# A change to a kernel

A Trainium2 kernel in Tile. Each change is traced through the code before it is run; then its result is given, and at the end why.

## The inputs

From the reference program:

~~~python
D_MODEL = 1024
BATCH = 1
SEQ = 512
DEPTH = 1
HEAD_DIM = 64
FOX_HEADS = 4
FOX_W = FOX_HEADS * HEAD_DIM
CONV_W = 256
CONV_K = 3
MLSTM_HEADS = 4
MLSTM_W = MLSTM_HEADS * HEAD_DIM
MLSTM_CHUNK = 64
SWA_Q_HEADS = 8
SWA_KV_HEADS = 2
SWA_W = SWA_Q_HEADS * HEAD_DIM
SWA_KV_W = SWA_KV_HEADS * HEAD_DIM
WINDOW = 128
Q_BLOCK = 128
REL_BUCKETS = 32
REL_MAX_DIST = 128
N_BRANCH = 4
D_FF = -(-8 * D_MODEL // (3 * 256)) * 256
EPS = 1e-6
SPLIT_SIZES = (FOX_W, FOX_W, FOX_W, FOX_HEADS,
               CONV_W, CONV_W, CONV_W,
               MLSTM_W, MLSTM_W, MLSTM_W, MLSTM_HEADS, MLSTM_HEADS, MLSTM_W,
               SWA_W, SWA_KV_W, SWA_KV_W,
               N_BRANCH * D_MODEL)
IN_COLS = sum(SPLIT_SIZES)
kernel_name = 'hybrid_fox_conv_mlstm_swa_block'
_drawn_inputs = setup_inputs
def setup_inputs(seed: int = 0) -> dict:
    key = jax.random.key(seed)
    ks = jax.random.split(key, 24)
    def nrm(k, shape, scale):
        return jax.random.normal(k, shape, jnp.float32) * scale
    return {
        'x': nrm(ks[0], (BATCH, SEQ, D_MODEL), 1.0),
        'rel_bias': nrm(ks[1], (REL_BUCKETS, SWA_Q_HEADS), 0.5),
        'attn_norm': 1.0 + nrm(ks[2], (DEPTH, D_MODEL), 0.05),
        'w_in': nrm(ks[3], (DEPTH, D_MODEL, IN_COLS), D_MODEL ** -0.5),
        'fox_f_bias': 3.0 + nrm(ks[4], (DEPTH, FOX_HEADS), 1.0),
        'fox_q_gain': 1.0 + nrm(ks[5], (DEPTH, HEAD_DIM), 0.05),
        'fox_k_gain': 1.0 + nrm(ks[6], (DEPTH, HEAD_DIM), 0.05),
        'conv_w': nrm(ks[7], (DEPTH, CONV_K, CONV_W), CONV_K ** -0.5),
        'mlstm_i_bias': nrm(ks[8], (DEPTH, MLSTM_HEADS), 0.1),
        'mlstm_f_bias': 4.0 + nrm(ks[9], (DEPTH, MLSTM_HEADS), 1.0),
        'mlstm_h_gain': 1.0 + nrm(ks[10], (DEPTH, MLSTM_W), 0.05),
        'swa_q_gain': 1.0 + nrm(ks[11], (DEPTH, HEAD_DIM), 0.05),
        'swa_k_gain': 1.0 + nrm(ks[12], (DEPTH, HEAD_DIM), 0.05),
        'swa_sinks': nrm(ks[13], (DEPTH, SWA_Q_HEADS), 1.0),
        'w_fox_out': nrm(ks[14], (DEPTH, FOX_W, D_MODEL), FOX_W ** -0.5),
        'w_conv_out': nrm(ks[15], (DEPTH, CONV_W, D_MODEL), CONV_W ** -0.5),
        'w_mlstm_out': nrm(ks[16], (DEPTH, MLSTM_W, D_MODEL), MLSTM_W ** -0.5),
        'w_swa_out': nrm(ks[17], (DEPTH, SWA_W, D_MODEL), SWA_W ** -0.5),
        'w_merge_out': nrm(ks[18], (DEPTH, D_MODEL, D_MODEL), D_MODEL ** -0.5),
        'ffn_norm': 1.0 + nrm(ks[19], (DEPTH, D_MODEL), 0.05),
        'w_gate': nrm(ks[20], (DEPTH, D_MODEL, D_FF), D_MODEL ** -0.5),
        'w_up': nrm(ks[21], (DEPTH, D_MODEL, D_FF), D_MODEL ** -0.5),
        'w_down': nrm(ks[22], (DEPTH, D_FF, D_MODEL), D_FF ** -0.5),
    }
def setup_inputs(seed=0):
    import zlib
    import numpy as np
    out = dict(_drawn_inputs(seed))
    spreads = {}
    factors = {'fox_q_gain': 7.141,
     'fox_k_gain': 7.031,
     'mlstm_i_bias': 64.0,
     'mlstm_h_gain': 4.112,
     'swa_q_gain': 8.0,
     'swa_k_gain': 8.0,
     'swa_sinks': 200.0,
     'rel_bias': 3.178}
    for name, (base, spread) in spreads.items():
        noise = np.random.default_rng([zlib.crc32(name.encode()), seed]).standard_normal(out[name].shape)
        drawn = base * np.exp(spread * noise) if base else spread * noise
        out[name] = __import__('jax').numpy.asarray(drawn.astype(out[name].dtype))
    for name, factor in factors.items():
        out[name] = (out[name] * factor).astype(out[name].dtype)
    return out
~~~

## The kernel

This version passes the check below.

~~~python
from contextlib import ExitStack
import concourse.bass as bass
import concourse.tile as tile
from concourse import mybir
from concourse.masks import make_identity
from concourse._compat import with_exitstack
F32 = mybir.dt.float32
F32R = mybir.dt.float32r
BF16 = mybir.dt.bfloat16
AF = mybir.ActivationFunctionType
ALU = mybir.AluOpType
PSUM = bass.MemoryType.PSUM
DRAM = bass.MemoryType.DRAM
P = 128
D = 1024
NT = 512
NB = NT // P
KO = D // P
HD = 64
DFF = 2816
FB = DFF // P
EPS = 1e-6
NEG = -1.0e30
BIG = 3.0e38
LW = 384
FOX_H, ML_H, SWA_H, SWA_KV = 4, 4, 8, 2
NV = 396
MG0, FF0, DN0 = 65, 73, 117
MG_ORDER = (0, 4, 1, 5, 2, 6, 3, 7)
PARTS = ("PPPWWW", "WWWWWW", "WWWWW", "WWWWW")
C_AN, C_FN, C_FQ, C_FK, C_SQ, C_SK, C_HG, C_CW, C_GB = 0, 8, 16, 17, 18, 19, 20, 22, 28
N_COL = 29
TUNE = {
    "n_s": 55, "n_wk": 11, "w_raw": 6, "w_buf": 4, "w_ahead": 4, "mm": 4,
    "norm_lag": 18, "fox_p": 5, "fox_t": 4, "fox_v": 6, "swa_p": 10, "swa_t": 3, "swa_v": 5, "swa_d": 0,
    "ml_p": 4, "ml_v": 3, "ml_n": 8, "warm": 10, "xn_0": 14, "xn_p": 6,
}
@with_exitstack
def kernel_body(
    ctx: ExitStack,
    tc: tile.TileContext,
    xT: bass.AP,
    cols: bass.AP,
    sinks: bass.AP,
    rel_bias: bass.AP,
    onehot: bass.AP,
    w_tok: bass.AP,
    w_str: bass.AP,
    outT: bass.AP,
):
    nc = tc.nc
    const = ctx.enter_context(tc.tile_pool(name="const", bufs=1))
    big = ctx.enter_context(tc.tile_pool(name="big", bufs=1))
    psum = ctx.enter_context(tc.tile_pool(name="psum", bufs=1, space=PSUM))
    dram = ctx.enter_context(tc.tile_pool(name="dram", bufs=1, space=DRAM))
    N_S, N_WK = TUNE["n_s"], TUNE["n_wk"]
    W_RAW, W_BUF, W_AHEAD = TUNE["w_raw"], TUNE["w_buf"], TUNE["w_ahead"]
    def s_tile(name, dt=F32):
        return big.tile([P, NT], dt, tag="s", name=name, bufs=N_S)
    def wk(name, dt=F32):
        return big.tile([P, NT], dt, tag="wk", name=name, bufs=N_WK)
    def ps_mm(name):
        return psum.tile([P, NT], F32, tag="mm", name=name, bufs=TUNE["mm"])
    def ps_at(name):
        return psum.tile([P, NT], F32, tag="at", name=name, bufs=8 - TUNE["mm"])
    def small(name, n):
        return big.tile([P, n], F32, tag=f"sm{n}", name=name, bufs=4)
    nc.scalar.preload_act_table_set("natural_log_exp_and_others")
    col = const.tile([P, N_COL], F32, name="col")
    xc, wr = [], []
    for ko in range(KO):
        xc.append(wk(f"xc{ko}"))
        nc.sync.dma_start(xc[ko], xT[ko * P:(ko + 1) * P, :])
        if ko % 2 == 0:
            wr.append(big.tile([P, 2 * NV], F32, tag="wraw", name=f"wnr{ko}", bufs=W_RAW))
            if ko == 0:
                nc.sync.dma_start(col, cols)
                nc.sync.dma_start(wr[0][:, 0:NV], w_tok[0, :, 0:NV])
                nc.sync.dma_start(wr[0][:, NV:], w_tok[0, :, NV:])
            else:
                nc.sync.dma_start(wr[-1], w_tok[ko // 2])
    ident = const.tile([P, P], F32, name="ident")
    make_identity(nc, ident)
    ident_bf = const.tile([P, P], BF16, name="ident_bf")
    nc.gpsimd.tensor_copy(ident_bf, ident)
    ones = const.tile([P, 2], F32, name="ones")
    nc.gpsimd.memset(ones, 1.0)
    ones_r = const.tile([P, P], F32R, name="ones_r")
    nc.gpsimd.memset(ones_r.bitcast(F32), 1.0)
    blk = const.tile([P, P], F32R, name="blk")
    nc.gpsimd.memset(blk.bitcast(F32), 0.0)
    nc.gpsimd.memset(blk.bitcast(F32)[0:HD, 0:HD], 1.0)
    nc.gpsimd.memset(blk.bitcast(F32)[HD:P, HD:P], 1.0)
    mask_f = const.tile([P, P], F32, name="mask_f")
    nc.gpsimd.memset(mask_f, 0.0)
    nc.gpsimd.affine_select(
        out=mask_f, in_=mask_f, pattern=[[-1, P]], compare_op=ALU.is_ge,
        fill=NEG, base=0, channel_multiplier=1,
    )
    mask_bf = const.tile([P, P], BF16, name="mask_bf")
    nc.gpsimd.tensor_copy(mask_bf, mask_f)
    qgain = const.tile([P, 2], F32, name="qgain")
    nc.gpsimd.tensor_scalar(qgain[:, 0:1], col[:, C_FQ:C_FQ + 1], HD ** -0.5, None, op0=ALU.mult)
    nc.gpsimd.tensor_scalar(qgain[:, 1:2], col[:, C_SQ:C_SQ + 1], HD ** -0.5, None, op0=ALU.mult)
    def nc_table(name):
        tc.keep_in_program_order(nc.scalar.preload_act_table_set(name))
    def mm3(out, a, b, start, stop):
        nc.tensor.matmul(out, a[0], b[0], start=start, stop=False)
        nc.tensor.matmul(out, a[0], b[1], start=False, stop=False)
        nc.tensor.matmul(out, a[1], b[0], start=False, stop=stop)
    def split(hi, lo, src):
        nc.scalar.copy(hi, src)
        nc.vector.tensor_tensor(lo, src, hi.bitcast(F32), op=ALU.subtract)
    def scaled_split(hi, lo, src, scale):
        nc.scalar.activation(hi, src, AF.Copy, scale=scale)
        nc.vector.scalar_tensor_tensor(
            lo, src, scale, hi.bitcast(F32), op0=ALU.mult, op1=ALU.subtract)
    def rsqrt(v, out, y0, t):
        nc.scalar.activation(t, v, AF.Ln)
        nc.scalar.activation(y0, t, AF.Exp, scale=-0.5)
        nc.scalar.activation(t, y0, AF.Square)
        nc.vector.scalar_tensor_tensor(t, t, -0.5, v, op0=ALU.mult, op1=ALU.mult)
        nc.vector.scalar_tensor_tensor(out, t, 1.5, y0, op0=ALU.add, op1=ALU.mult)
    loads, jobs = [], []
    stream = {"load": 0, "job": 0, "raw": {}, "ready": []}
    sums, ta = {}, {}
    def load_whole(t):
        def go(raw):
            nc.sync.dma_start(raw, w_str[t])
        return go
    def load_cols(at, n):
        def go(raw):
            done = 0
            while done < n:
                t, o = divmod(at + done, 2 * NT)
                m = min(n - done, 2 * NT - o)
                nc.sync.dma_start(raw[:, done:done + m], w_str[DN0 + t, :, o:o + m])
                done += m
        return go
    def load_b2(f):
        def go(raw):
            src = w_str[FF0 + 2 * f:FF0 + 2 * f + 2]
            ta[f] = big.tile([P, 2, NT], F32, tag="ysw", name=f"fta{f}", bufs=4)
            nc.sync.dma_start(ta[f], src[:, :, 0:NT].rearrange("i p c -> p i c"))
            nc.sync.dma_start(raw.rearrange("p (i c) -> p i c", i=2), src[:, :, NT:].rearrange("i p c -> p i c"))
            nc.gpsimd.dma_start(ta[f], src[1].rearrange("p (i c) -> p i c", i=2), accum_op=ALU.add)
        return go
    def load_b11(f):
        def go(raw):
            nc.sync.dma_start(raw[:, 0:NT], w_str[FF0 + 2 * f, :, 0:NT])
        return go
    def src_raw(i, n=2 * NT):
        return lambda: stream["raw"][i][:, 0:n]
    def src_t2(f, i):
        def go():
            raw = stream["raw"][i + 1]
            nc.vector.tensor_tensor(raw[:, NT:], ta[f][:, 0], stream["raw"][i][:, NT:], op=ALU.add)
            return raw
        return go
    def src_t4(f, i):
        def go():
            t = wk(f"ftb{f}")
            nc.vector.tensor_tensor(t, stream["raw"][i + 1][:, NT:], stream["raw"][i][:, 0:NT], op=ALU.add)
            return t
        return go
    def add_whole(t):
        jobs.append((len(loads), src_raw(len(loads)), 2))
        loads.append(load_whole(t))
    for t in list(range(MG0)) + [MG0 + d for d in MG_ORDER]:
        add_whole(t)
    f = 0
    for part in PARTS:
        f0 = f
        for kind in part:
            if kind == "P":
                add_whole(FF0 + 2 * f)
                add_whole(FF0 + 2 * f + 1)
            else:
                i = len(loads)
                loads += [load_b2(f), load_b11(f)]
                jobs += [(i, src_t2(f, i), 2), (i, lambda f=f: ta[f].rearrange("p i c -> p (i c)"), 2),
                         (i, src_raw(i), 2), (i, src_t4(f, i), 1)]
            f += 1
        for d in range(KO):
            jobs.append((len(loads), src_raw(len(loads), (f - f0) * P), 0))
            loads.append(load_cols((d * FB + f0) * P, (f - f0) * P))
    def w_split():
        i = stream["job"]
        stream["job"] = i + 1
        first, src, halves = jobs[i]
        while stream["load"] < min(first + W_RAW, len(loads)):
            n = stream["load"]
            stream["load"] = n + 1
            stream["raw"][n] = big.tile([P, 2 * NT], F32, tag="wraw", name=f"wr{n}", bufs=W_RAW)
            loads[n](stream["raw"][n])
        hi = big.tile([P, 2 * NT], F32R, tag="whi", name=f"wh{i}", bufs=W_BUF)
        lo = big.tile([P, 2 * NT], F32R, tag="wlo", name=f"wl{i}", bufs=W_BUF)
        raw = src()
        n = raw.shape[-1]
        split(hi[:, 0:n], lo[:, 0:n], raw)
        if halves == 2:
            for h in (slice(0, NT), slice(NT, 2 * NT)):
                stream["ready"].append((1, (hi[:, h], lo[:, h])))
        else:
            stream["ready"].append((2, (hi[:, 0:n], lo[:, 0:n])))
    def w_take():
        while sum(n for n, _ in stream["ready"]) <= W_AHEAD and stream["job"] < len(jobs):
            w_split()
        return stream["ready"].pop(0)[1]
    def w_blk(w, j, n=P):
        return w[0][:, j * n:(j + 1) * n], w[1][:, j * n:(j + 1) * n]
    background, deferred = [], []
    pace = {"period": 4, "count": 0, "mixed": False}
    def later(steps, fn):
        deferred.append([steps, fn])
    def bg():
        while background:
            try:
                next(background[0])
                return
            except StopIteration:
                background.pop(0)
    def tick():
        for d in deferred:
            d[0] -= 1
        due = [d for d in deferred if d[0] <= 0]
        for d in due:
            deferred.remove(d)
            d[1]()
        pace["count"] += 1
        if pace["count"] >= pace["period"] and (pace["mixed"] or not deferred):
            pace["count"] = 0
            bg()
    def flush(keep=0):
        while deferred:
            deferred.pop(0)[1]()
        while len(background) > keep:
            bg()
    warm = s_tile("warm", BF16)
    nc.vector.memset(warm, 0.0)
    pw = ps_mm("warm_ps")
    for _ in range(TUNE["warm"]):
        nc.tensor.matmul(pw, warm[:, 0:P], warm, start=True, stop=True)
    xg = []
    ssq = wk("ssq")
    ps_n = [ps_at(f"psn{t}") for t in range(NB)]
    for ko in range(KO):
        g = col[:, C_AN + ko:C_AN + ko + 1]
        if ko < 4:
            x2t = big.tile([P, 2, NT], F32R, tag="ysw", name=f"xhl{ko}", bufs=4)
            xh, xl = x2t[:, 0], x2t[:, 1]
        else:
            xh, xl = s_tile(f"xh{ko}", F32R), s_tile(f"xl{ko}", F32R)
        scaled_split(xh, xl, xc[ko], g)
        xg.append((xh, xl))
        half = slice((ko % 2) * NV, (ko % 2) * NV + NV)
        if ko % 2 == 0:
            wnh = big.tile([P, 2 * NV], F32R, tag="whi", name=f"wnh{ko}", bufs=W_BUF)
            wnl = big.tile([P, 2 * NV], F32R, tag="wlo", name=f"wnl{ko}", bufs=W_BUF)
            if ko:
                split(wnh, wnl, wr[ko // 2])
        if ko == 0:
            nc.vector.tensor_copy(wnh[:, half], wr[0][:, half])
            nc.vector.tensor_tensor(wnl[:, half], wr[0][:, half], wnh.bitcast(F32)[:, half], op=ALU.subtract)
        if ko == 1:
            split(wnh[:, half], wnl[:, half], wr[0][:, half])
        wh, wl = wnh[:, half], wnl[:, half]
        for t in range(NB):
            tb = slice(t * P, (t + 1) * P)
            mm3(ps_n[t][:, 0:NV], (xh[:, tb], xl[:, tb]), (wh, wl), ko == 0, ko == KO - 1)
        if ko == 0:
            nc.scalar.activation(ssq, xc[ko], AF.Square)
        else:
            sq = wk(f"xsq{ko}")
            nc.scalar.activation(sq, xc[ko], AF.Square)
            nc.vector.tensor_tensor(ssq, ssq, sq, op=ALU.add)
    rb_ = s_tile("r_b")
    epsv = s_tile("epsv")
    r_sq = s_tile("r_sq")
    rcol = const.tile([P, NB], F32, name="rcol")
    def norm_rows(ssq, r_out, epsv_out, tag):
        pv = (ps_mm if tag == "a" else ps_at)(f"pv_{tag}")
        h, l = wk(f"sh_{tag}", F32R), wk(f"sl_{tag}", F32R)
        nc.vector.tensor_copy(h, ssq)
        nc.vector.tensor_tensor(l, ssq, h.bitcast(F32), op=ALU.subtract)
        nc.tensor.matmul(pv, ones_r, h, start=True, stop=False)
        nc.tensor.matmul(pv, ones_r, l, start=False, stop=True)
        v = wk(f"v_{tag}")
        nc.vector.tensor_scalar(v, pv, 1.0 / D, EPS, op0=ALU.mult, op1=ALU.add)
        if epsv_out is not None:
            nc.vector.tensor_scalar(epsv_out, v, EPS, None, op0=ALU.mult)
        rsqrt(v, r_out, wk(f"y0_{tag}"), wk(f"t_{tag}"))
    pc = ps_mm("pc")
    pcv = pc[:, 0:2 * NB].rearrange("p (t c) -> p t c", c=2)
    for t in range(NB):
        nc.tensor.matmul(pcv[:, t, :], ssq[:, t * P:(t + 1) * P], ones[:, 0:2], start=True, stop=True)
    vc, yc, tcl = small("vc", 4), small("yc", 4), small("tcl", 4)
    nc.vector.tensor_scalar(vc, pcv[:, :, 0], 1.0 / D, EPS, op0=ALU.mult, op1=ALU.add)
    rsqrt(vc, rcol, yc, tcl)
    norm_rows(ssq, rb_, epsv, "a")
    nc.scalar.activation(r_sq, rb_, AF.Square)
    snk = const.tile([P, SWA_H], F32, name="snk")
    nc.sync.dma_start(snk, bass.AP(sinks.tensor, sinks.offset, [[0, P], [1, SWA_H]]))
    rb = const.tile([33, SWA_H], F32, name="rb")
    nc.gpsimd.memset(rb, NEG)
    nc.sync.dma_start(rb[0:32, :], rel_bias)
    oh = s_tile("oh")[0:33, 0:LW]
    nc.sync.dma_start(oh, onehot)
    nsnk = const.tile([P, SWA_H], F32, name="nsnk")
    nc.gpsimd.tensor_scalar(nsnk, snk, -1.0, None, op0=ALU.mult)
    vf = [s_tile(f"vf{t}", F32R) for t in range(NB)]
    vs2 = [s_tile(f"vs{i}", F32R) for i in range(2)]
    vs = [vs2[t // 2][:, (t % 2) * 256:(t % 2) * 256 + 256] for t in range(NB)]
    gc = wk("gc")
    nc.gpsimd.memset(gc[:, 0:NB * 96], 0.0)
    gcv = gc[:, 0:NB * 96].rearrange("p (t g) -> p t g", g=96)
    for t in range(NB):
        r1 = rcol[:, t:t + 1]
        for v, c0, n in ((vf[t], 0, FOX_H), (vs[t], 256, SWA_KV)):
            vv = v.rearrange("p (h u d) -> p h u d", h=n, u=2)
            src = ps_n[t][:, c0:c0 + n * HD].rearrange("p (h d) -> p h d", h=n)
            scaled_split(vv[:, :, 0, :], vv[:, :, 1, :], src, r1)
        gdst = gcv[:, t, :].rearrange("p (a b) -> p a b", b=32)[:, :, 0:4]
        nc.vector.tensor_scalar(
            gdst, ps_n[t][:, 384:396].rearrange("p (a b) -> p a b", b=4), r1, None, op0=ALU.mult)
    d_rows = dram.tile([12, NT], F32, name="d_rows")
    acol = const.tile([P, NB, 4], F32, name="acol")
    negc, negm, gexp = [], [], []
    def bcast_row(name, row, part=P):
        t = s_tile(name)
        nc.scalar.dma_start(t, bass.AP(d_rows.tensor, d_rows.offset + row * NT, [[0, P], [1, NT]]))
        return t
    def gate_rows():
        yield
        pg = ps_at("pg")
        for t in range(NB):
            nc.tensor.transpose(pg[0:96, t * P:(t + 1) * P], gcv[:, t, :], ident)
        u = wk("g_u")
        nc.vector.tensor_scalar(u[0:96], pg[0:96], col[0:96, C_GB:C_GB + 1], None, op0=ALU.add)
        yield
        a = wk("g_a")
        nc.scalar.activation(a[0:64], u[0:64], AF.Abs)
        nc.scalar.activation(a[0:64], a[0:64], AF.Exp, scale=-1.0)
        nc.scalar.activation(a[0:64], a[0:64], AF.Ln, bias=1.0)
        nc.vector.scalar_tensor_tensor(
            a[0:64], u[0:64], 0.0, a[0:64], op0=ALU.min, op1=ALU.subtract)
        on = wk("g_on")
        nc.gpsimd.memset(on[0:64], 1.0)
        c = wk("g_c")
        nc.vector.tensor_tensor_scan(c[0:64], on[0:64], a[0:64], 0.0, op0=ALU.mult, op1=ALU.add)
        nc.vector.tensor_scalar(a[0:4], c[0:4], -1.0, None, op0=ALU.mult)
        nc.scalar.dma_start(d_rows[0:4], a[0:4])
        yield
        ai = wk("g_ai")
        nc.gpsimd.memset(ai[0:64], 0.0)
        nc.vector.tensor_copy(ai[32:36], u[64:68])
        nc.vector.tensor_tensor(ai[32:36], ai[32:36], c[32:36], op=ALU.subtract)
        m = wk("g_m")
        nc.vector.tensor_tensor_scan(m[32:36], on[32:36], ai[32:36], 0.0, op0=ALU.mult, op1=ALU.max)
        nc.vector.tensor_tensor(u[32:36], c[32:36], m[32:36], op=ALU.add)
        nc.scalar.activation(u[32:36], u[32:36], AF.Exp, scale=-1.0)
        nc.scalar.dma_start(d_rows[8:12], u[32:36])
        nc.vector.tensor_scalar(m[32:36], m[32:36], -1.0, None, op0=ALU.mult)
        nc.scalar.dma_start(d_rows[4:8], m[32:36])
        yield
        pa = ps_at("pa")
        for t in range(NB):
            nc.tensor.transpose(pa[:, t * 64:(t + 1) * 64], ai[0:64, t * P:(t + 1) * P], ident[0:64, 0:64])
        nc.vector.tensor_copy(acol, pa[:, 0:256].rearrange("p (t c) -> p t c", c=64)[:, :, 32:36])
        yield
    def ml_rows():
        for hh in range(ML_H):
            negm.append(bcast_row(f"negm{hh}", 4 + hh))
        for p in range(2):
            t = s_tile(f"gexp{p}")
            for j in range(2):
                nc.scalar.dma_start(
                    t[j * HD:(j + 1) * HD],
                    bass.AP(d_rows.tensor, d_rows.offset + (8 + 2 * p + j) * NT, [[0, HD], [1, NT]]))
            gexp.append(t)
    d_line = dram.tile([SWA_H, LW], F32, name="d_line")
    biasw = []
    def swa_bias_line():
        pl = ps_at("pl")
        nc.tensor.matmul(pl[0:SWA_H, 0:LW], rb, oh, start=True, stop=True)
        ln = wk("ln")
        nc.vector.tensor_copy(ln[0:SWA_H, 0:LW], pl[0:SWA_H, 0:LW])
        nc.scalar.dma_start(d_line, ln[0:SWA_H, 0:LW])
        yield
    def swa_bias_load():
        for i in range(4):
            t = s_tile(f"bw{i}")
            nc.scalar.dma_start(
                t.rearrange("p (h k) -> p h k", h=2),
                bass.AP(d_line.tensor, d_line.offset + 2 * i * LW,
                        [[1, P], [LW, 2], [1, 256]]))
            biasw.append(t)
    xn = []
    def normed_input(ko):
        t = wk(f"xs{ko}")
        nc.sync.dma_start(t, xT[ko * P:(ko + 1) * P, :])
        nc.vector.scalar_tensor_tensor(
            t, t, col[:, C_AN + ko:C_AN + ko + 1], rb_, op0=ALU.mult, op1=ALU.mult)
        h, l = s_tile(f"xnh{ko}", F32R), s_tile(f"xnl{ko}", F32R)
        split(h, l, t)
        xn.append((h, l))
    def proj(name, moving=None):
        ps = ps_mm(name)
        mv = moving or xn
        for ko in range(KO):
            if ko % 4 == 0:
                w = w_take()
            mm3(ps, w_blk(w, ko % 4), mv[ko], ko == 0, ko == KO - 1)
            tick()
        return ps
    def rev(t):
        n = t.shape[-1]
        return bass.AP(t.tensor, t.offset + P - 1, [t.ap[0], [P, n // P], [-1, P]])
    def q_stack(name, src, scale=1.0, falling=False):
        out = []
        for j in range(2):
            own, oth = slice(j * HD, j * HD + HD), slice(HD - j * HD, P - j * HD)
            t = s_tile(f"{name}q{j}", F32R)
            if falling:
                s3 = src[own].rearrange("p (b t) -> p b t", t=P)
                hi, lo = rev(t[own]), rev(t[oth])
                nc.scalar.copy(hi, s3)
                nc.vector.tensor_tensor(lo, s3, rev(t.bitcast(F32)[own]), op=ALU.subtract)
            elif scale == 1.0:
                split(t[own], t[oth], src[own])
            else:
                scaled_split(t[own], t[oth], src[own], scale)
            out.append(t)
        return out
    def k_stack(name, src):
        out = []
        for j in range(2):
            own, oth = slice(j * HD, j * HD + HD), slice(HD - j * HD, P - j * HD)
            a, b = s_tile(f"{name}a{j}", F32R), s_tile(f"{name}b{j}", F32R)
            nc.scalar.copy(a[own], src[own])
            nc.gpsimd.dma_start(a[oth], a[own])
            nc.vector.tensor_tensor(b[own], src[own], a.bitcast(F32)[own], op=ALU.subtract)
            nc.gpsimd.dma_start(b[oth], b[own])
            out.append((a, b))
        return out
    def head_normed(name, ps, gain, eps, then, lag=None):
        qg, sq = s_tile(f"{name}g"), s_tile(f"{name}s")
        nc.scalar.activation(sq, ps, AF.Square)
        nc.scalar.activation(qg, ps, AF.Copy, scale=gain)
        s2 = sum_split(name, sq, ps)
        later(lag or TUNE["norm_lag"], lambda: head_normed_rest(name, qg, sq, s2, eps, then))
    def sum_split(name, sq, src):
        h, l = s_tile(f"{name}u", F32R), s_tile(f"{name}w", F32R)
        if src is None:
            nc.vector.tensor_copy(h, sq)
        else:
            nc.scalar.activation(h, src, AF.Square)
        nc.vector.tensor_tensor(l, sq, h.bitcast(F32), op=ALU.subtract)
        return h, l
    def head_sums(pm, s2):
        nc.tensor.matmul(pm, blk, s2[0], start=True, stop=False)
        nc.tensor.matmul(pm, blk, s2[1], start=False, stop=True)
    def head_normed_rest(name, qg, sq, s2, eps, then):
        pm = ps_at(f"{name}m")
        head_sums(pm, s2)
        v, y0 = wk(f"{name}v"), wk(f"{name}y")
        if eps is None:
            nc.vector.tensor_scalar(v, pm, 1.0 / HD, EPS, op0=ALU.mult, op1=ALU.add)
        else:
            nc.vector.scalar_tensor_tensor(v, pm, 1.0 / HD, eps, op0=ALU.mult, op1=ALU.add)
        rsqrt(v, sq, y0, sq)
        nc.vector.tensor_tensor(qg, qg, sq, op=ALU.mult)
        then(qg)
    y = {}
    def pt_split(name, src, n):
        h, l = wk(f"{name}h", F32R), wk(f"{name}l", F32R)
        split(h[:, 0:n], l[:, 0:n], src)
        return h, l
    def staged(items, *stages):
        for i in range(len(items) + max(lag for lag, _ in stages)):
            for lag, fn in reversed(stages):
                if 0 <= i - lag < len(items):
                    fn(*items[i - lag])
            yield
    def fox_attention():
        prob, trans, outs, sums = {}, {}, {}, {}
        def scores(h, qt):
            q2, (ka, kb) = fq[h // 2][h % 2], fk[h // 2][h % 2]
            n = (qt + 1) * P
            ps = ps_at(f"fs{h}_{qt}")
            qb = q2[:, qt * P:(qt + 1) * P]
            nc.tensor.matmul(ps[:, 0:n], qb, ka[:, 0:n], start=True, stop=False)
            nc.tensor.matmul(ps[:, 0:n], qb, kb[:, 0:n], start=False, stop=False)
            nc.tensor.matmul(ps[:, qt * P:n], ident_bf, mask_bf, start=False, stop=True)
            s, st = s_tile(f"fp{h}_{qt}"), small(f"fst{h}_{qt}", 4)
            nc.vector.tensor_tensor_reduce(
                out=s[:, 0:n], in0=ps[:, 0:n], in1=negc[h][:, 0:n], scale=-1.0, scalar=BIG,
                op0=ALU.add, op1=ALU.min, accum_out=st[:, 0:1])
            nc.scalar.activation(s[:, 0:n], s[:, 0:n], AF.Exp, bias=st[:, 0:1], scale=-1.0,
                                 accum_out=st[:, 1:2])
            nc.vector.reciprocal(st[:, 2:3], st[:, 1:2])
            nc.vector.tensor_scalar(s[:, 0:n], s[:, 0:n], st[:, 2:3], None, op0=ALU.mult)
            prob[h, qt] = s
        def transposes(h, b):
            c0, n = b * P, NT - b * P
            pt = ps_at(f"ft{h}_{b}")
            for qt in range(b, NB):
                nc.tensor.transpose(
                    pt[:, (qt - b) * P:(qt - b + 1) * P], prob[h, qt][:, c0:c0 + P], ident)
            trans[h, b] = pt_split(f"fx{h}_{b}", pt[:, 0:n], n)
        def values(h, b):
            p, j = h // 2, h % 2
            c0, n = b * P, NT - b * P
            if b == 0:
                outs[h] = ps_at(f"fo{h}")
                if j == 0:
                    sums[p] = wk(f"fy{p}")
            po, th, vv = outs[h], trans.pop((h, b)), vf[b][:, h * P:(h + 1) * P]
            nc.tensor.matmul(po[:, c0:NT], vv, th[0][:, 0:n], start=b == 0, stop=False)
            nc.tensor.matmul(po[:, c0:NT], vv, th[1][:, 0:n], start=False, stop=b == NB - 1)
            if b == NB - 1:
                tmp = wk(f"fv{h}")
                nc.scalar.copy(tmp[0:HD], po[HD:P])
                nc.vector.tensor_tensor(sums[p][j * HD:(j + 1) * HD], po[0:HD], tmp[0:HD], op=ALU.add)
                if j:
                    yh, yl = s_tile(f"yfh{p}", F32R), s_tile(f"yfl{p}", F32R)
                    split(yh, yl, sums[p])
                    y["fox"].append((yh, yl))
        items = [(h, i) for h in range(FOX_H) for i in range(NB)]
        yield from staged(items, (0, scores), (TUNE["fox_t"], transposes), (TUNE["fox_v"], values))
    def swa_attention():
        ysw = []
        for g in range(SWA_KV):
            t = [big.tile([P, 2, NT], F32R, tag="ysw", name=f"ys{n}{g}", bufs=4) for n in "hl"]
            ysw.append(t)
            y["swa"].extend((t[0][:, i, :], t[1][:, i, :]) for i in range(2))
        prob, trans = {}, {}
        def keys(b):
            return (0, 1) if b == 0 else ((b - 1) * P, 2)
        def scores(b, g):
            ka, kb = sk[g]
            k0, nk = keys(b)
            n = nk * P
            st = small(f"sst{b}_{g}", 16)
            nm, sm, sn, rc = (st[:, 4 * i:4 * i + 4] for i in range(4))
            pp = []
            for i in range(2):
                ps = ps_at(f"ss{b}_{g}_{i}")
                s = s_tile(f"sp{b}_{g}_{i}")
                for j in range(2):
                    hd = 4 * g + 2 * i + j
                    o = ps[:, j * 256:j * 256 + n]
                    qb = sq_[hd // 2][j][:, b * P:(b + 1) * P]
                    nc.tensor.matmul(o, qb, ka[:, k0:k0 + n], start=True, stop=False)
                    nc.tensor.matmul(o, qb, kb[:, k0:k0 + n], start=False, stop=True)
                for j in range(2):
                    hd = 4 * g + 2 * i + j
                    bw = biasw[hd // 2][:, j * 256 + 256 - n:j * 256 + 256]
                    nc.vector.tensor_tensor_reduce(
                        out=s[:, j * 256:j * 256 + n], in0=ps[:, j * 256:j * 256 + n], in1=bw,
                        scale=-1.0, scalar=BIG, op0=ALU.add, op1=ALU.min,
                        accum_out=nm[:, 2 * i + j:2 * i + j + 1])
                pp.append(s)
            nc.vector.tensor_tensor(nm, nm, nsnk[:, 4 * g:4 * g + 4], op=ALU.min)
            nc.vector.tensor_tensor(sn, nm, snk[:, 4 * g:4 * g + 4], op=ALU.add)
            nc.scalar.activation(sn, sn, AF.Exp)
            for e in range(4):
                o = pp[e // 2][:, (e % 2) * 256:(e % 2) * 256 + n]
                nc.scalar.activation(o, o, AF.Exp, bias=nm[:, e:e + 1], scale=-1.0,
                                     accum_out=sm[:, e:e + 1])
            nc.vector.tensor_tensor(sm, sm, sn, op=ALU.add)
            nc.vector.reciprocal(rc, sm)
            for e in range(4):
                o = pp[e // 2][:, (e % 2) * 256:(e % 2) * 256 + n]
                nc.vector.tensor_scalar(o, o, rc[:, e:e + 1], None, op0=ALU.mult)
            prob[b, g] = pp
        def transposes(b, g):
            pp = prob.pop((b, g))
            for kk in range(keys(b)[1]):
                pt = ps_at(f"sx{b}_{g}_{kk}")
                for e in range(4):
                    c0 = (e % 2) * 256 + kk * P
                    nc.tensor.transpose(pt[:, e * P:(e + 1) * P], pp[e // 2][:, c0:c0 + P], ident)
                trans[b, g, kk] = pt_split(f"sy{b}_{g}_{kk}", pt, NT)
        def values(b, g):
            k0, nk = keys(b)
            po = ps_at(f"so{b}_{g}")
            for kk in range(nk):
                vv = vs[k0 // P + kk][:, g * P:(g + 1) * P]
                th = trans.pop((b, g, kk))
                nc.tensor.matmul(po, vv, th[0], start=kk == 0, stop=False)
                nc.tensor.matmul(po, vv, th[1], start=False, stop=kk == nk - 1)
            tmp, ys = wk(f"sv{b}_{g}"), wk(f"sw{b}_{g}")
            nc.scalar.copy(tmp[0:HD], po[HD:P])
            pov, tmv = (t.rearrange("p (i j t) -> p i j t", i=2, j=2) for t in (po, tmp))
            ysv = ys[:, 0:256].rearrange("p (i t) -> p i t", i=2)
            for j in range(2):
                nc.vector.tensor_tensor(ysv[j * HD:(j + 1) * HD], pov[0:HD, :, j, :], tmv[0:HD, :, j, :], op=ALU.add)
            yh, yl = ysw[g]
            ysr = bass.AP(ysv.tensor, ysv.offset + P - 1, [ysv.ap[0], ysv.ap[1], [-1, P]])
            split(yh[:, :, b * P:(b + 1) * P], yl[:, :, b * P:(b + 1) * P], ysr)
        items = [(b, g) for b in range(NB) for g in range(SWA_KV)]
        yield from staged(items, (0, scores), (TUNE["swa_t"], transposes), (TUNE["swa_v"], values))
    def ml_attention(pair):
        weights, outs, hs = {}, {}, {}
        def scores(h, b):
            q2, (ka, kb) = mq[h // 2][h % 2], mk[h // 2][h % 2]
            c0, n = b * P, NT - b * P
            ps = ps_at(f"ms{h}_{b}")
            nc.tensor.matmul(ps[:, 0:n], ka[:, c0:c0 + P], q2[:, c0:NT], start=True, stop=False)
            nc.tensor.matmul(ps[:, 0:n], kb[:, c0:c0 + P], q2[:, c0:NT], start=False, stop=True)
            e = wk(f"me{h}_{b}")
            nc.vector.tensor_scalar(e[:, 0:n], negm[h][:, c0:NT], acol[:, b, h:h + 1], 0.0,
                                    op0=ALU.add, op1=ALU.min)
            nc.scalar.activation(e[:, 0:n], e[:, 0:n], AF.Exp)
            nc.gpsimd.affine_select(
                out=e[:, 0:P], in_=e[:, 0:P], pattern=[[1, P]], compare_op=ALU.is_ge,
                fill=0.0, base=0, channel_multiplier=-1)
            nc.vector.tensor_tensor(e[:, 0:n], ps[:, 0:n], e[:, 0:n], op=ALU.mult)
            weights[h, b] = pt_split(f"mx{h}_{b}", e[:, 0:n], n)
        def values(h, b):
            p = h // 2
            c0, n = b * P, NT - b * P
            if b == 0:
                outs[h] = ps_at(f"mo{h}")
            po, th, vv = outs[h], weights.pop((h, b)), vm[b]
            mm3(po[:, c0:NT], (vv[0][:, h * P:(h + 1) * P], vv[1][:, h * P:(h + 1) * P]),
                (th[0][:, 0:n], th[1][:, 0:n]), b == 0, b == NB - 1)
            if b < NB - 1 or h % 2 == 0:
                return
            pe, po = outs[h - 1], outs[h]
            dn, hh, sq = wk(f"mdn{p}"), wk(f"mh{p}"), wk(f"msq{p}")
            nc.scalar.activation(dn[0:HD], pe[HD:P], AF.Abs)
            nc.scalar.activation(dn[HD:P], po[0:HD], AF.Abs)
            nc.vector.tensor_tensor(dn, dn, gexp[p], op=ALU.max)
            for t in range(NB):
                nc.vector.reciprocal(dn[:, t * P:(t + 1) * P], dn[:, t * P:(t + 1) * P])
            nc.vector.tensor_tensor(hh[0:HD], pe[0:HD], dn[0:HD], op=ALU.mult)
            nc.vector.tensor_tensor(hh[HD:P], po[HD:P], dn[HD:P], op=ALU.mult)
            nc.scalar.activation(sq, hh, AF.Square)
            hs[p] = (dn, hh, sq, sum_split(f"ms{p}", sq, None))
        def normed(h, b):
            if b < NB - 1 or h % 2 == 0:
                return
            p = h // 2
            dn, hh, sq, s2 = hs[p]
            pm = ps_at(f"mpm{p}")
            head_sums(pm, s2)
            v = wk(f"mv{p}")
            nc.vector.tensor_scalar(v, pm, 1.0 / HD, EPS, op0=ALU.mult, op1=ALU.add)
            rsqrt(v, sq, dn, sq)
            nc.vector.scalar_tensor_tensor(hh, hh, col[:, C_HG + p:C_HG + p + 1], sq, op0=ALU.mult, op1=ALU.mult)
            nc.vector.scalar_tensor_tensor(hh, mo[p], 1.0, hh, op0=ALU.add, op1=ALU.mult)
            yh, yl = s_tile(f"ymh{p}", F32R), s_tile(f"yml{p}", F32R)
            scaled_split(yh, yl, hh, 0.5)
            y["mlstm"].append((yh, yl))
        items = [(2 * pair + j, b) for j in range(2) for b in range(NB)]
        yield from staged(items, (0, scores), (TUNE["ml_v"], values), (TUNE["ml_n"], normed))
    y["fox"], y["conv"], y["swa"], y["mlstm"] = [], [], [], []
    fq, fk, sq_, sk, mq, mk, mo, vm = [], [], [], [], [], [], [], []
    gr, bl = gate_rows(), swa_bias_line()
    for n in (8, 18, 28, 40, 50):
        later(n, lambda: next(gr, None))
    later(56, lambda: next(bl, None))
    for hh in range(FOX_H):
        later(60 + 2 * hh, lambda hh=hh: negc.append(bcast_row(f"negc{hh}", hh)))
    for ko in range(KO):
        later(TUNE["xn_0"] + TUNE["xn_p"] * ko, lambda ko=ko: normed_input(ko))
    for p in range(2):
        ps = proj(f"pfk{p}", xg)
        head_normed(f"fk{p}", ps, col[:, C_FK:C_FK + 1], epsv, lambda k, p=p: fk.append(k_stack(f"fk{p}", k)),
                    lag=(18, 56)[p])
        ps = proj(f"pfq{p}", xg)
        head_normed(f"fq{p}", ps, qgain[:, 0:1], epsv, lambda q, p=p: fq.append(q_stack(f"fq{p}", q)),
                    lag=(18, 56)[p])
    for p in range(2):
        ps = proj(f"pcu{p}", xg)
        u = wk(f"cu{p}")
        nc.vector.tensor_tensor(u, ps, r_sq, op=ALU.mult)
        ps = proj(f"pcc{p}", xg)
        z = wk(f"cz{p}")
        nc.vector.tensor_tensor(z, ps, u, op=ALU.mult)
        cw = [col[:, C_CW + 2 * k + p:C_CW + 2 * k + p + 1] for k in range(3)]
        nc.scalar.activation(u, z, AF.Copy, scale=cw[2])
        nc.vector.scalar_tensor_tensor(u[:, 1:], z[:, :-1], cw[1], u[:, 1:], op0=ALU.mult, op1=ALU.add)
        nc.vector.scalar_tensor_tensor(u[:, 2:], z[:, :-2], cw[0], u[:, 2:], op0=ALU.mult, op1=ALU.add)
        nc.vector.tensor_tensor(u, u, rb_, op=ALU.mult)
        ps = proj(f"pcb{p}", xg)
        nc.vector.tensor_tensor(u, ps, u, op=ALU.mult)
        yh, yl = s_tile(f"ych{p}", F32R), s_tile(f"ycl{p}", F32R)
        split(yh, yl, u)
        y["conv"].append((yh, yl))
    acc = [None] * KO
    merged = []
    def gated(br, last, period=0, then=None):
        ys = y[br]
        nk = len(ys)
        per = 4 // nk
        w_out = None
        for d in range(KO):
            if d % per == 0:
                w_out = w_take()
            pg = proj(f"g{br}{d}")
            po = ps_mm(f"o{br}{d}")
            for k in range(nk):
                mm3(po, w_blk(w_out, (d % per) * nk + k), ys[k], k == 0, k == nk - 1)
                tick()
            t = wk(f"t{br}{d}")
            nc.scalar.activation(t, pg, AF.Tanh, scale=0.5)
            if acc[d] is None:
                acc[d] = s_tile(f"acc{d}")
                nc.vector.scalar_tensor_tensor(acc[d], t, 1.0, po, op0=ALU.add, op1=ALU.mult)
            else:
                nc.vector.scalar_tensor_tensor(t, t, 1.0, po, op0=ALU.add, op1=ALU.mult)
                nc.vector.tensor_tensor(acc[d], acc[d], t, op=ALU.add)
            if last:
                mh, ml = s_tile(f"mgh{d}", F32R), s_tile(f"mgl{d}", F32R)
                scaled_split(mh, ml, acc[d], 0.5)
                merged.append((mh, ml))
            if d == TUNE["swa_d"] and then is not None:
                pace["period"] = period
                background.append(then())
    flush()
    pace["period"] = TUNE["fox_p"]
    background.append(fox_attention())
    gated("conv", False)
    pace["mixed"] = True
    swa_bias_load()
    nc_table("natural_log_exp_and_others")
    ps = proj("psk")
    head_normed("sk", ps, col[:, C_SK:C_SK + 1], None, lambda k: sk.extend(k_stack("sk", k)))
    for p in range(4):
        ps = proj(f"psq{p}")
        head_normed(f"sq{p}", ps, qgain[:, 1:2], None, lambda q, p=p: sq_.append(q_stack(f"sq{p}", q, falling=True)))
    pace["mixed"] = False
    while background:
        bg()
    gated("fox", False, TUNE["swa_p"], swa_attention)
    wv = [w_take() for _ in range(4)]
    for t in range(NB):
        ps = ps_mm(f"pmv{t}")
        tb = slice(t * P, (t + 1) * P)
        for ko in range(KO):
            w = wv[ko // 2]
            mm3(ps[:, 0:256], (xn[ko][0][:, tb], xn[ko][1][:, tb]), w_blk(w, ko % 2, 256), ko == 0, ko == KO - 1)
            if ko % 2:
                tick()
        vh, vl = s_tile(f"vmh{t}", F32R), s_tile(f"vml{t}", F32R)
        vhv, vlv = (v.rearrange("p (g u d) -> p g u d", g=2, u=4) for v in (vh, vl))
        nc.gpsimd.memset(vhv[:, :, 1:3, :].bitcast(F32), 1.0)
        nc.gpsimd.memset(vlv[:, :, 1:3, :].bitcast(F32), 0.0)
        src = ps[:, 0:256].rearrange("p (g u d) -> p g u d", g=2, u=2)
        for j in range(2):
            split(vhv[:, :, 3 * j, :], vlv[:, :, 3 * j, :], src[:, :, j, :])
        vm.append((vh, vl))
    ml_rows()
    for p in range(2):
        ps = proj(f"pmk{p}")
        mk.append(k_stack(f"mk{p}", ps))
        ps = proj(f"pmq{p}")
        mq.append(q_stack(f"mq{p}", ps, HD ** -0.5))
        ps = proj(f"pmo{p}")
        t = s_tile(f"mo{p}")
        nc.scalar.activation(t, ps, AF.Tanh, scale=0.5)
        mo.append(t)
        if p == 0:
            flush()
            pace["period"] = TUNE["ml_p"]
        background.append(ml_attention(p))
    gated("swa", False)
    flush()
    gated("mlstm", True)
    HT = NT // 2
    x2 = [None] * KO
    xg_f = [None] * KO
    left = {n: [None] * 4 for n in ("a11", "a12", "a22", "s1", "s2", "s3", "s4")}
    x2g = [None] * KO
    ssq2 = wk("ssq2")
    def left_sums(k):
        lo_, hi_ = xg_f[k], xg_f[k + 4]
        ss = [s_tile(f"ls{k}{i}") for i in range(2)]
        sv = [ss[i // 2][:, (i % 2) * HT:(i % 2) * HT + HT] for i in range(4)]
        t1, t2 = slice(0, HT), slice(HT, NT)
        nc.vector.tensor_tensor(sv[0], lo_[:, t2], hi_[:, t2], op=ALU.subtract)
        nc.vector.tensor_tensor(sv[1], sv[0], lo_[:, t1], op=ALU.subtract)
        nc.vector.tensor_tensor(sv[2], lo_[:, t1], lo_[:, t2], op=ALU.subtract)
        nc.vector.tensor_tensor(sv[3], hi_[:, t1], sv[1], op=ALU.add)
        for i in range(2):
            h, l = s_tile(f"lh{k}{i}", F32R), s_tile(f"ll{k}{i}", F32R)
            split(h, l, ss[i])
            left[f"s{2 * i + 1}"][k], left[f"s{2 * i + 2}"][k] = (h[:, t1], l[:, t1]), (h[:, t2], l[:, t2])
        h, l = x2g[k + 4]
        left["a12"][k], left["a22"][k] = (h[:, t1], l[:, t1]), (h[:, t2], l[:, t2])
        h, l = x2g[k]
        left["a11"][k] = (h[:, t1], l[:, t1])
    xr = {}
    def x_load(n):
        if n < KO:
            d = MG_ORDER[n]
            xr[d] = wk(f"xr{d}")
            nc.sync.dma_start(xr[d], xT[d * P:(d + 1) * P, :])
    x_load(0)
    x_load(1)
    for n, d in enumerate(MG_ORDER):
        x_load(n + 2)
        ps = proj(f"mg{d}", merged)
        t = s_tile(f"x2_{d}")
        nc.vector.tensor_tensor(t, ps, xr.pop(d), op=ALU.add)
        x2[d] = t
        xg_f[d] = s_tile(f"xgf{d}")
        nc.scalar.activation(xg_f[d], t, AF.Copy, scale=col[:, C_FN + d:C_FN + d + 1])
        h, l = s_tile(f"x2h{d}", F32R), s_tile(f"x2l{d}", F32R)
        split(h, l, xg_f[d])
        x2g[d] = (h, l)
        if n == 0:
            nc.scalar.activation(ssq2, t, AF.Square)
        else:
            sq = wk(f"x2sq{d}")
            nc.scalar.activation(sq, t, AF.Square)
            nc.vector.tensor_tensor(ssq2, ssq2, sq, op=ALU.add)
        if n in (3, 5):
            left_sums((n - 3) // 2)
    r2 = s_tile("r2")
    def product(ps, w, a, start, stop):
        for k in range(4):
            wb = slice(k * P, (k + 1) * P)
            (wh, wl), (ah, al) = w, left[a][k]
            nc.tensor.matmul(ps, wh[:, wb], ah, start=start and k == 0, stop=False, skip_group_check=True)
            nc.tensor.matmul(ps, wh[:, wb], al, start=False, stop=False, skip_group_check=True)
            nc.tensor.matmul(ps, wl[:, wb], ah, start=False, stop=stop and k == 3, skip_group_check=True)
    def plain_unit(f, whole):
        gt, ut = wk(f"gt{f}"), wk(f"ut{f}")
        pg = proj(f"fg{f}", x2g)
        if f == 0:
            norm_rows(ssq2, r2, None, "f")
        nc.vector.tensor_tensor(gt, pg, r2, op=ALU.mult)
        nc.scalar.activation(gt, gt, AF.Silu)
        pu = proj(f"fu{f}", x2g)
        nc.vector.tensor_tensor(ut, pu, gt, op=ALU.mult)
        if f < 2:
            left_sums(f + 2)
        return ut
    def block_unit(f, whole):
        bA, bB = ps_mm(f"fa{f}")[:, 0:HT], ps_at(f"fb{f}")[:, 0:HT]
        bC, bD = ps_mm(f"fc{f}")[:, 0:HT], ps_at(f"fd{f}")[:, 0:HT]
        gt, ut, vt = wk(f"gt{f}"), wk(f"ut{f}"), wk(f"vt{f}")
        t1, t2 = slice(0, HT), slice(HT, NT)
        product(bA, w_take(), "a11", True, True)
        nc.scalar.copy(gt[:, t2], bA)
        product(bB, w_take(), "s2", True, True)
        nc.vector.tensor_tensor(ut[:, t1], gt[:, t2], bB, op=ALU.add)
        product(bC, w_take(), "s1", True, True)
        w_t3 = w_take()
        product(bA, w_take(), "a12", False, True)
        nc.scalar.copy(gt[:, t1], bA)
        product(bB, w_t3, "s3", False, True)
        nc.vector.tensor_tensor(ut[:, t2], gt[:, t2], bB, op=ALU.add)
        nc.vector.tensor_tensor(vt[:, t2], bC, ut[:, t2], op=ALU.subtract)
        w_22 = w_take()
        product(bD, w_take(), "a22", True, True)
        nc.vector.tensor_tensor(gt[:, t2], ut[:, t2], bD, op=ALU.add)
        nc.vector.tensor_tensor(gt, gt, r2, op=ALU.mult)
        nc.scalar.activation(gt, gt, AF.Silu)
        if whole:
            nc.vector.tensor_tensor(gt, gt, r2, op=ALU.mult)
        product(bC, w_22, "s4", False, True)
        nc.vector.tensor_tensor(vt[:, t1], bC, ut[:, t1], op=ALU.subtract)
        nc.vector.tensor_tensor(vt, vt, gt, op=ALU.mult)
        return vt
    f = 0
    for p, part in enumerate(PARTS):
        act = []
        for kind in part:
            ut = (plain_unit if kind == "P" else block_unit)(f, p == len(PARTS) - 1)
            ah, al = s_tile(f"ah{f}", F32R), s_tile(f"al{f}", F32R)
            split(ah, al, ut)
            act.append((ah, al))
            f += 1
        end = p == len(PARTS) - 1
        banks, dw = {}, {}
        def down(d, js, cs=slice(0, NT)):
            if d not in dw:
                dw[d] = w_take()
            if (d, cs.start) not in banks:
                banks[d, cs.start] = ps_mm(f"dn{p}_{d}_{cs.start}")
            for j in js:
                ah, al = act[j]
                mm3(banks[d, cs.start][:, cs], w_blk(dw[d], j), (ah[:, cs], al[:, cs]), j == 0, j == len(act) - 1)
        for d in range(2):
            down(d, range(len(act) - 1))
        for d in range(KO):
            o = wk(f"o{p}_{d}")
            n = NT // 2 if end and d == KO - 1 else NT
            for c in range(0, NT, n):
                cs = slice(c, c + n)
                down(d, range(len(act) - 1 if d < 2 else 0, len(act)), cs)
                ps = banks[d, c]
                if end:
                    nc.vector.tensor_tensor(o[:, cs], ps[:, cs], x2[d][:, cs], op=ALU.add)
                    nc.sync.dma_start(outT[d * P:(d + 1) * P, cs], o[:, cs])
                else:
                    nc.vector.tensor_tensor(o, ps, r2, op=ALU.mult)
                    nc.vector.tensor_tensor(x2[d], x2[d], o, op=ALU.add)
_INS = ["xT", "cols", "sinks", "rel_bias", "onehot", "w_tok", "w_str"]
_OUTS = [((D, NT), "float32")]
_TC = {"schedule_with_timeline_sim": True}
def _layout(inputs):
    import numpy as np
    i = {k: np.asarray(v) for k, v in inputs.items()}
    f32 = i["x"].dtype
    w_in = i["w_in"][0]
    sizes = [("fq", 256), ("fk", 256), ("fv", 256), ("ff", 4), ("cu", 256), ("cb", 256), ("cc", 256),
             ("mq", 256), ("mk", 256), ("mv", 256), ("mi", 4), ("mf", 4), ("mo", 256),
             ("sq", 512), ("sk", 128), ("sv", 128), ("g", 4096)]
    part, o = {}, 0
    for n, s in sizes:
        part[n] = w_in[:, o:o + s]
        o += s
    def blocks(w):
        k, m = w.shape
        return w.reshape(k // P, P, m // P, P).transpose(2, 1, 0, 3).reshape(m // P, P, k)
    def out_blocks(w):
        k, m = w.shape
        b = blocks(w)
        n = NT // k
        return b.reshape(m // P // n, n, P, k).transpose(0, 2, 1, 3).reshape(m // P // n, P, NT)
    w_tok = np.concatenate([part["fv"], part["sv"], part["ff"], part["mf"], part["mi"]], axis=1)
    w_tok = w_tok.reshape(KO // 2, 2, P, NV).transpose(0, 2, 1, 3).reshape(KO // 2, P, 2 * NV)
    B = {n: blocks(part[n]) for n in ("fq", "fk", "cu", "cb", "cc", "mq", "mk", "mo", "sq", "sk", "g")}
    seq = []
    def add(*tiles):
        for t in tiles:
            seq.extend(t.reshape(P, -1, NT).transpose(1, 0, 2))
    for p in range(2):
        add(B["fk"][p], B["fq"][p])
    for p in range(2):
        add(B["cu"][p], B["cc"][p], B["cb"][p])
    def gates(br, w):
        ob = out_blocks(w)
        per = NT // w.shape[0]
        for d in range(KO):
            if d % per == 0:
                add(ob[d // per])
            add(B["g"][br * KO + d])
    gates(1, i["w_conv_out"][0])
    add(*B["sk"], *B["sq"])
    gates(0, i["w_fox_out"][0])
    add(*part["mv"].reshape(4, 2, P, 256).transpose(0, 2, 1, 3).reshape(4, P, NT))
    for p in range(2):
        add(B["mk"][p], B["mq"][p], B["mo"][p])
    gates(3, i["w_swa_out"][0])
    gates(2, i["w_mlstm_out"][0])
    add(*blocks(i["w_merge_out"][0]))
    wg, wu = blocks(i["w_gate"][0]), blocks(i["w_up"][0])
    for f in range(FB):
        add(wg[f], wu[f])
    add(blocks(i["w_down"][0]).transpose(1, 0, 2).reshape(P, -1))
    w_str = np.stack(seq).reshape(-1, 2, P, NT).transpose(0, 2, 1, 3).reshape(-1, P, 2 * NT)
    cols = np.zeros((P, N_COL), f32)
    cols[:, C_AN:C_AN + KO] = i["attn_norm"][0].reshape(KO, P).T
    cols[:, C_FN:C_FN + KO] = i["ffn_norm"][0].reshape(KO, P).T
    for c, n in ((C_FQ, "fox_q_gain"), (C_FK, "fox_k_gain"), (C_SQ, "swa_q_gain"), (C_SK, "swa_k_gain")):
        cols[:, c] = np.tile(i[n][0], 2)
    cols[:, C_HG:C_HG + 2] = i["mlstm_h_gain"][0].reshape(2, P).T
    cols[:, C_CW:C_CW + 6] = i["conv_w"][0].reshape(6, P).T
    cols[0:4, C_GB] = i["fox_f_bias"][0]
    cols[32:36, C_GB] = i["mlstm_f_bias"][0]
    cols[64:68, C_GB] = i["mlstm_i_bias"][0]
    oh = np.zeros((33, LW), np.float32)
    n = np.arange(P)
    large = 16 + (np.log(np.maximum(n, 1).astype(np.float32) / np.float32(16))
                  / np.float32(np.log(8.0)) * np.float32(16)).astype(np.int32)
    bucket = np.where(n < 16, n, np.minimum(large, 31))
    oh[32, :] = 1.0
    for dist in range(P):
        oh[32, 255 - dist] = 0.0
        oh[bucket[dist], 255 - dist] = 1.0
    return {
        "xT": i["x"][0].T, "cols": cols, "sinks": i["swa_sinks"][0], "rel_bias": i["rel_bias"],
        "onehot": oh, "w_tok": w_tok, "w_str": w_str,
    }
def kernel(**inputs):
    import numpy as _np
    import concourse.bacc as _bacc
    import concourse.tile as _tile
    from concourse import mybir as _mybir
    from concourse.bass_utils import run_bass_kernel_spmd as _run
    laid = _layout(inputs)
    nc = _bacc.Bacc("TRN2", target_bir_lowering=False, num_devices=1)
    arrays, args = {}, []
    for name in _INS:
        a = _np.ascontiguousarray(laid[name])
        arrays[f"in_{name}_dram"] = a
        args.append(nc.dram_tensor(f"in_{name}_dram", a.shape, _mybir.dt.from_np(a.dtype), kind="ExternalInput").ap())
    for i, (shape, dtype) in enumerate(_OUTS):
        dt = _mybir.dt.from_np(_np.dtype(dtype))
        args.append(nc.dram_tensor(f"out_{i}_dram", shape, dt, kind="ExternalOutput").ap())
    with _tile.TileContext(nc, **_TC) as tc:
        kernel_body(tc, *args)
    r = _run(nc, [arrays], core_ids=[0])
    got = r.results[0]["out_0_dram"]
    return _np.ascontiguousarray(got.T)[None]
~~~

## The check

Each version is built for the chip and then run in the instruction-level simulator with its race detector on. The run must end, and the outputs must be finite and agree with the reference within bounds. A version can fail by a data race, a semaphore race, a deadlock, NaN or inf, wrong values, a read of memory that it has not written, or a refusal by the build. The simulator fills memory that was never written with NaN and refuses most reads of bytes that still belong to an earlier tile. Tile gives a tile its slot at its first write; tiles of one tag take their slots in the order in which the code first writes them, while other ready work may be reordered; a deadlock over slots is found when the kernel is built. The race detector takes semaphore waits and drains, with what follows from them, as order. Queue order serves between TensorE's matmuls and transposes, except in the row-tile case below; on another engine it does not order a compute instruction's write after an earlier compute instruction's read, whatever the distance. It also counts as data races, when nothing orders them, two engines on one PSUM bank and 32-partition quadrant, reads included; two matmuls from different row tiles of one tiling mode into one bank and quadrant; and two Pool instructions in which different Q7 cores both read or both write the same 16 partitions, the cores being counted from each operand's start partition. A wait on an engine's compute instruction covers its earlier compute instructions. Most reads of SBUF or PSUM bytes last written under another tensor's name are refused, padding included.

## Change 1, to the kernel above

~~~diff
--- before.py
+++ after.py
@@ -27,7 +27,7 @@
 NV = 396
 MG0, FF0, DN0 = 65, 73, 117
 MG_ORDER = (0, 4, 1, 5, 2, 6, 3, 7)
-PARTS = ("PPPWWW", "WWWWWW", "WWWWW", "WWWWW")
+PARTS = ("PPPWWWW", "WWWWWWWW", "WWWWWWW")
 C_AN, C_FN, C_FQ, C_FK, C_SQ, C_SK, C_HG, C_CW, C_GB = 0, 8, 16, 17, 18, 19, 20, 22, 28
 N_COL = 29
 TUNE = {
~~~

### Trace

1. The diff has one hunk: `PARTS` goes from lengths 6, 6, 5, 5 to 7, 8, 7. It touches the job list (`load_cols` widths, tag "wraw"), the "whi"/"wlo" widths, the number of `ah{f}`/`al{f}` tiles of tag "s" held per part, the `down` loops (tag "mm" banks), and the number of additions into `x2[d]`. No semaphore is written by hand.

2. Does the partition still cover the 22 units of `FB`? 7+8+7 = 22, with three "P" units first as before, so `plain_unit` serves f = 0..2 and `left_sums(f + 2)` still runs for f = 0 and 1. `whole` is true for f = 15..21, the units of the last part. Covered.

3. Do the down weights fit their tiles? `load_cols((d * FB + f0) * P, (f - f0) * P)` has n = 896, 1024, 896. `raw` is 2*NT = 1024 columns, so the middle part fills it exactly. For d = 0, f0 = 7: at = 896, the first piece is tile 0, o = 896, m = 128; the second is tile 1, o = 0, m = 896. For d = 7, f0 = 15: at = (154+15)*128 = 21632, t = 21, o = 128, m = 896; DN0+21 = 138, the last tile (22 tiles from 117). `w_blk(dw[d], j)` reaches j = 7, columns 896..1023. In bounds.

4. Does the order of jobs still match that of `w_take`? Jobs give all units of a part and then 8 down entries; the compute runs the units, then `down` with d = 0, 1, then 2..7, taking each once. The two orders agree. `halves` 0 still adds a single entry weighing 2.

5. Can tag "s" hold the larger `act`? `N_S` is 55. Tiles of "s" that must stay live throughout the second part (f = 7..14):
 - `x2_{d}`: 8, read and rewritten by `nc.vector.tensor_tensor(x2[d], x2[d], o, op=ALU.add)` and read again in the last part;
 - `x2h`/`x2l`: 16, since `left["a11"]` views the low four pairs, and `left["a12"]`, `left["a22"]` the high four;
 - `lh{k}{i}`/`ll{k}{i}`: 4 per k, 16 in all, serving "s1".."s4";
 - `r2`: 1.
 Every `block_unit` reads a11, s2, s1, a12, s3, a22 and s4, and the last part's seven units read them too, so none of these is freed. The sum is 41. `xgf{d}` and `ls{k}{i}` end with the left sums, and the merged and attention tiles end before, so they do not count.

6. Act tiles: two per unit, first written by `split(ah, al, ut)`. The old longest part needed 12: 41+12 = 53, within 55, which agrees with the passing code. The new first part needs 14: 41+14 = 55, an exact fit. Its tiles are freed by its own `down` loop, which needs no more "s" tiles, so part one can finish.

7. The second part needs 16: 41+16 = 57. After f = 13, fourteen act tiles are held and all 55 slots are taken. `ah14` is the fifteenth; its first write, `nc.scalar.copy(hi, src)`, needs a slot. Could an earlier act tile be freed first? `ah7` is read by `mm3(..., w_blk(dw[d], j), ...)` for every d up to 7, so its release comes after `down(7, ...)`.

8. Could reordering bring the d = 7 read forward, ahead of `ah14`? `dn1_7` is a tile of "mm" with 4 slots. The banks of d = 0..3 are freed only by the multiply with `r2`, after the group with j = 7, which reads `act[7]` = `ah14`. So `dn1_4` onwards get no bank before `ah14` exists. The cycle closes: `ah14` waits for release of an act tile, which waits for d = 7, which waits for banks held by groups that need `ah14`.

9. Elsewhere: the "mm" and "at" use per unit is unchanged, and "wk" still takes `gt`, `ut`, `vt` and `o` tiles freed as they go. The whole tag "s" has fixed bytes, so SBUF space does not grow.

10. Weighing: indices, widths and weight order hold; the only fault is the slot count of step 7, which depends on no schedule, since 57 tiles must coexist in 55 slots. Nothing would run before it, because a cycle over slots is found when the kernel is built. The forecast is a deadlock at build.

Verdict before the run: it deadlocks (chance of passing: 3 in 100).

### Result

The version deadlocked.

~~~text
DeadlockException: Deadlock detected!
Tile fta19_7172 (needed by I-7173, InstDMACopy from kernel.py::144) is waiting for a slot of tag 'ysw' of pool 'big' (bufs=4); all of that tag's slots are held by fta15_6733, fta16_6811, fta17_6882, fta18_7040.
Tile wh139_6778 (needed by I-6780, InstTensorCopy from kernel.py::112) is waiting for a slot of tag 'whi' of pool 'big' (bufs=4); all of that tag's slots are held by wh135_6632, wh136_6666, wh137_6706, wh138_6737.
Tile wr121_6810 (needed by I-6813, InstDMACopy from kernel.py::145) is waiting for a slot of tag 'wraw' of pool 'big' (bufs=6); all of that tag's slots are held by wr115_6626, wr116_6629, wr117_6663, wr118_6703, wr119_6732, wr120_6776.
Tile ah14_6699 (needed by I-6701, InstTensorCopy from kernel.py::112) is waiting for a slot of tag 's' of pool 'big' (bufs=55); all of that tag's slots are held by ah10_6176, ah11_6307, ah12_6437, ah13_6567, ah7_5783, ah8_5914, ah9_6045, al10_6177, al11_6308, al12_6438, al13_6568, al7_5784, al8_5915, al9_6046, lh00_4418, lh01_4422, lh10_4520, lh11_4524, lh20_4708, lh21_4712, lh30_4796, lh31_4800, ll00_4419, ll01_4423, ll10_4521, ll11_4525, ll20_4709, ll21_4713, ll30_4797, ll31_4801, r2_4615, x2_0_4271, x2_1_4357, x2_2_4459, x2_3_4559, x2_4_4313, x2_5_4401, x2_6_4503, x2_7_4604, x2h0_4275, x2h1 [cut]
If the tiles on a line above must be live at the same time, raise bufs= for their tag or give some of them another tag.
  line 998, in kernel: with _tile.TileContext(nc, **_TC) as tc:
~~~

## Trying a fix

Step 7 found this: the tag "s" line has `ah14_6699` waiting while `ah7` to `ah13` with their `al` partners sit beside the 41 standing tiles (the list is cut after `x2h1`). A repair must place the eight-unit part where those standing tiles end before its eighth pair: last.

~~~diff
--- before.py
+++ after.py
@@ -28,5 +28,5 @@
 MG0, FF0, DN0 = 65, 73, 117
 MG_ORDER = (0, 4, 1, 5, 2, 6, 3, 7)
-PARTS = ("PPPWWWW", "WWWWWWWW", "WWWWWWW")
+PARTS = ("PPPWWWW", "WWWWWWW", "WWWWWWWW")
 C_AN, C_FN, C_FQ, C_FK, C_SQ, C_SK, C_HG, C_CW, C_GB = 0, 8, 16, 17, 18, 19, 20, 22, 28
 N_COL = 29
~~~

Parts one and two peak at 41+14 = 55. In the last part `ah21` and `al21` are first written after the last `product`, so the 32 tiles behind `left`, and `r2`, can be released before them. Down columns from f0 = 14 end at 22528, inside tile 138. The risk is zero headroom: `ah14` must wait for the second part's `down(7, ...)`, which needs no "s" tile and precedes it. A pass looks likely. Chance of passing: 91 in 100.

The patched version passed the check.

The run confirms that three parts fit when the eight-unit part comes last; the patched version was not run on a chip. It cures the fault: before the last pair is written, its demand on tag "s" really falls, with no slot or wait added. All three parts are kept, though with zero headroom at 55. "A repair must place" is too strong: two more slots of tag "s" would serve as well, if there were room for them. Raising `"n_s": 55` to 57 takes 4 KiB more per partition. The SBUF pools as printed already add up to about 207 KiB, and the Trainium skill's page "SBUF — State Buffer" puts the usable space at about 208 KiB, so another tag would have to give up slots. No run tested this.

## Why change 1 failed

The rule that decides is slots per tag against tiles live together: a tile keeps its slot until its last reader, and a first write that finds none waits. It comes from the code and the message. Before the change, parts of at most six units protected these lines: 41 + 12 = 53. The waits on 'ysw', 'whi' and 'wraw' are likely later weight loads and splits stuck behind the one on tag 's'.

On a chip. The build stops while the instructions are being ordered, so no program exists and nothing reaches a chip.

The trace in hindsight. The forecast was right, by the true cause. Step 7 decided it, with the live set counted in step 5, and step 8 settled that no reordering frees an early act tile. Step 6's exact fit for the first part is borne out twice: the message shows the second part's tiles already holding slots, and the patched version, with two parts at that same fit, passed. The message also lists waits on three other tags, which the trace did not predict. That a larger `n_s` would let the partition of change 1 through is not run.

To carry over. When a change regroups loop units whose results stay live until the group's end, count the long-lived tiles of that tag plus those of the largest group against `bufs`, and check whether any of them could be released before the group's last result is written.
